# Moving the first pair's probability transposes in the sliding-window attention from TensorE and ScalarE to VectorE

A Trainium2 kernel in raw Bass, reviewed for correctness before it was run.

## The reference

~~~python
import jax, jax.numpy as jnp
from jax import lax
import numpy as np
D_MODEL = 2048
BATCH = 1
SEQ = 256
DEPTH = 1
CHUNK = 64
EPS = 1e-6
RET_HEADS = 8
RET_QK_DIM = D_MODEL // 16
RET_V_DIM = D_MODEL // 8
RET_QK_WIDTH = RET_HEADS * RET_QK_DIM
RET_V_WIDTH = RET_HEADS * RET_V_DIM
ROPE_BASE = 10000.0
ATT_HEAD_DIM = 64
ATT_Q_HEADS = D_MODEL // ATT_HEAD_DIM
ATT_KV_HEADS = ATT_Q_HEADS // 8
ATT_Q_WIDTH = ATT_Q_HEADS * ATT_HEAD_DIM
ATT_KV_WIDTH = ATT_KV_HEADS * ATT_HEAD_DIM
ATT_WINDOW = 128
WIN_CHUNKS = ATT_WINDOW // CHUNK
SPLITS = (RET_QK_WIDTH, RET_QK_WIDTH, RET_V_WIDTH, RET_V_WIDTH, ATT_Q_WIDTH, ATT_KV_WIDTH, ATT_KV_WIDTH)
IN_WIDTH = sum(SPLITS)
N_BRANCHES = 2
D_FF = 4 * D_MODEL
kernel_name = "hybrid_retention_swa_sink_gated_block"
def rms_norm(x, g):
    xf = x.astype(jnp.float32)
    y = xf * lax.rsqrt(jnp.mean(xf * xf, axis=-1, keepdims=True) + EPS)
    return (y * g.astype(jnp.float32)).astype(x.dtype)
def rotary(t, pos):
    half = t.shape[-1] // 2
    inv = ROPE_BASE ** (-jnp.arange(half, dtype=jnp.float32) / half)
    ang = pos[:, None] * inv[None, :]
    cos = jnp.cos(ang)[None, :, None, :]
    sin = jnp.sin(ang)[None, :, None, :]
    tf = t.astype(jnp.float32)
    t1, t2 = tf[..., :half], tf[..., half:]
    return jnp.concatenate([t1 * cos - t2 * sin, t1 * sin + t2 * cos], axis=-1)
def retention_chunkwise(q, k, v):
    b, s, h, dk = q.shape
    dv = v.shape[-1]
    nc = s // CHUNK
    log_gamma = jnp.log1p(-jnp.exp2(-5.0 - jnp.arange(h, dtype=jnp.float32)))
    qc = q.astype(jnp.float32).reshape(b, nc, CHUNK, h, dk)
    kc = (k.astype(jnp.float32) * dk ** -0.5).reshape(b, nc, CHUNK, h, dk)
    vc = v.astype(jnp.float32).reshape(b, nc, CHUNK, h, dv)
    pos = jnp.arange(CHUNK, dtype=jnp.float32)
    intra_decay = jnp.exp(log_gamma[:, None, None] * jnp.abs(pos[:, None] - pos[None, :]))
    scores = jnp.einsum('bnihd,bnjhd->bnhij', qc, kc) * intra_decay
    intra = jnp.einsum('bnhij,bnjhe->bnihe', scores, vc)
    k_decay = jnp.exp(log_gamma[:, None] * (CHUNK - 1 - pos)[None, :])
    kv = jnp.einsum('bnjhd,hj,bnjhe->nbhde', kc, k_decay, vc)
    chunk_decay = jnp.exp(log_gamma * CHUNK)[:, None, None]
    def step(state, kv_n):
        return state * chunk_decay + kv_n, state
    init = jnp.zeros((b, h, dk, dv), jnp.float32)
    _, states = lax.scan(step, init, kv)
    q_decay = jnp.exp(log_gamma[:, None] * (pos + 1.0)[None, :])
    inter = jnp.einsum('bnihd,hi,nbhde->bnihe', qc, q_decay, states)
    return (intra + inter).reshape(b, s, h, dv)
def sliding_window_gqa_sinks(q, k, v, sinks):
    b, s, hq, dh = q.shape
    hkv = k.shape[2]
    g = hq // hkv
    nc = s // CHUNK
    prev = WIN_CHUNKS - 1
    qc = q.reshape(b, nc, CHUNK, hkv, g, dh)
    def windows(t):
        tp = jnp.pad(t.reshape(b, nc, CHUNK, hkv, dh), ((0, 0), (prev, 0), (0, 0), (0, 0), (0, 0)))
        return jnp.concatenate([tp[:, i:i + nc] for i in range(WIN_CHUNKS)], axis=2)
    kw, vw = windows(k), windows(v)
    logits = jnp.einsum('bnqhgd,bnkhd->bhgnqk', qc, kw).astype(jnp.float32) * (dh ** -0.5)
    key_chunk = jnp.arange(nc)[:, None] - prev + jnp.arange(WIN_CHUNKS * CHUNK)[None, :] // CHUNK
    valid = (key_chunk >= 0)[:, None, :]
    logits = jnp.where(valid, logits, -jnp.inf)
    sink = sinks.astype(jnp.float32).reshape(hkv, g)[None, :, :, None, None, None]
    m = jnp.maximum(jnp.max(logits, axis=-1, keepdims=True), sink)
    p = jnp.exp(logits - m)
    p = p / (jnp.sum(p, axis=-1, keepdims=True) + jnp.exp(sink - m))
    out = jnp.einsum('bhgnqk,bnkhd->bnqhgd', p.astype(v.dtype), vw)
    return out.reshape(b, s, hq * dh)
def setup_inputs(seed: int = 0) -> dict:
    key = jax.random.key(seed)
    ks = jax.random.split(key, 14)
    f32 = jnp.float32
    def w(k, shape, fan_in):
        return jax.random.normal(k, shape, f32) * (fan_in ** -0.5)
    def gain(k, shape):
        return 1.0 + 0.02 * jax.random.normal(k, shape, f32)
    return {
        "x": jax.random.normal(ks[0], (BATCH, SEQ, D_MODEL), f32),
        "norm_mix_g": gain(ks[1], (DEPTH, D_MODEL)),
        "w_in": w(ks[2], (DEPTH, D_MODEL, IN_WIDTH), D_MODEL),
        "ret_norm_g": gain(ks[3], (DEPTH, RET_V_WIDTH)),
        "attn_sinks": 0.5 * jax.random.normal(ks[4], (DEPTH, ATT_Q_HEADS), f32),
        "w_ret_branch": w(ks[5], (DEPTH, RET_V_WIDTH, D_MODEL), RET_V_WIDTH),
        "w_attn_branch": w(ks[6], (DEPTH, ATT_Q_WIDTH, D_MODEL), ATT_Q_WIDTH),
        "w_gate": w(ks[7], (DEPTH, D_MODEL, N_BRANCHES * D_MODEL), D_MODEL),
        "w_out": w(ks[8], (DEPTH, D_MODEL, D_MODEL), D_MODEL),
        "norm_ffn_g": gain(ks[9], (DEPTH, D_MODEL)),
        "w_up": w(ks[10], (DEPTH, D_MODEL, D_FF), D_MODEL),
        "w_down": w(ks[11], (DEPTH, D_FF, D_MODEL), D_FF),
        "norm_final_g": gain(ks[12], (D_MODEL,)),
    }
def reference(x, norm_mix_g, w_in, ret_norm_g, attn_sinks, w_ret_branch, w_attn_branch,
              w_gate, w_out, norm_ffn_g, w_up, w_down, norm_final_g):
    b, s, _ = x.shape
    pos = jnp.arange(s, dtype=jnp.float32)
    offsets = np.cumsum(SPLITS)[:-1].tolist()
    for l in range(DEPTH):
        h = rms_norm(x, norm_mix_g[l])
        proj = jnp.einsum('bsd,de->bse', h, w_in[l])
        rq, rk, rv, rg, aq, ak, av = jnp.split(proj, offsets, axis=-1)
        rq = rotary(rq.reshape(b, s, RET_HEADS, RET_QK_DIM), pos)
        rk = rotary(rk.reshape(b, s, RET_HEADS, RET_QK_DIM), pos)
        ret = retention_chunkwise(rq, rk, rv.reshape(b, s, RET_HEADS, RET_V_DIM))
        ret = ret * lax.rsqrt(jnp.mean(ret * ret, axis=-1, keepdims=True) + EPS)
        ret = ret.reshape(b, s, RET_V_WIDTH) * ret_norm_g[l].astype(jnp.float32)
        ret = (jax.nn.silu(rg.astype(jnp.float32)) * ret).astype(x.dtype)
        y_ret = jnp.einsum('bse,ed->bsd', ret, w_ret_branch[l])
        att = sliding_window_gqa_sinks(aq.reshape(b, s, ATT_Q_HEADS, ATT_HEAD_DIM),
                                       ak.reshape(b, s, ATT_KV_HEADS, ATT_HEAD_DIM),
                                       av.reshape(b, s, ATT_KV_HEADS, ATT_HEAD_DIM),
                                       attn_sinks[l])
        y_att = jnp.einsum('bse,ed->bsd', att, w_attn_branch[l])
        gates = jax.nn.sigmoid(jnp.einsum('bsd,de->bse', h, w_gate[l]).astype(jnp.float32))
        g_ret, g_att = jnp.split(gates, N_BRANCHES, axis=-1)
        merged = (g_ret * y_ret.astype(jnp.float32) + g_att * y_att.astype(jnp.float32)).astype(x.dtype)
        x = x + jnp.einsum('bsd,de->bse', merged, w_out[l])
        h2 = rms_norm(x, norm_ffn_g[l])
        u = jnp.square(jax.nn.relu(jnp.einsum('bsd,df->bsf', h2, w_up[l])))
        x = x + jnp.einsum('bsf,fd->bsd', u, w_down[l])
    return rms_norm(x, norm_final_g)
_drawn_inputs = setup_inputs
def setup_inputs(seed=0):
    import zlib
    import numpy as np
    out = dict(_drawn_inputs(seed))
    spreads = {}
    factors = {'norm_mix_g': 3.837,
     'ret_norm_g': 22.49,
     'attn_sinks': 195.07,
     'norm_ffn_g': 11.478,
     'norm_final_g': 24.535}
    for name, (base, spread) in spreads.items():
        noise = np.random.default_rng([zlib.crc32(name.encode()), seed]).standard_normal(out[name].shape)
        drawn = base * np.exp(spread * noise) if base else spread * noise
        out[name] = __import__('jax').numpy.asarray(drawn.astype(out[name].dtype))
    for name, factor in factors.items():
        out[name] = (out[name] * factor).astype(out[name].dtype)
    return out
~~~

## The kernel before

This version passed the check below.

Parts that the change does not touch are left out, as marked.

~~~python
import concourse.bass as bass
from concourse import mybir
from contextlib import ExitStack
import numpy as np
P = 128
D = 2048
S = 256
TILES = S // P
COLS = 512
KCH = D // P
UNITS = 8
UCH = KCH // UNITS
SQ = 32
LOADS = 4
GROUPS = D // COLS
GCH = COLS // P
EPS = 1e-6
CHUNK = 64
NCHUNK = S // CHUNK
PAIRS = NCHUNK // 2
RET_HEADS = 8
RET_QK = D // 16
RET_V = D // 8
ATT_D = 64
KV_HEADS = 4
RET_COLS = S + (S - P)
ATT_SCALE = ATT_D ** -0.5
OFF_RQK = 0
OFF_RV = 2 * RET_HEADS * RET_QK
OFF_RG = OFF_RV + D
OFF_AQ = OFF_RG + D
OFF_AKV = OFF_AQ + D
SMALL = P + 2 * TILES * (RET_QK // 2) + 4 * KCH
KEYS = [(0, CHUNK, 0), (0, 2 * CHUNK, 0), (CHUNK, 2 * CHUNK, 1), (2 * CHUNK, 2 * CHUNK, 2)]
class Block:
    def __init__(self, first, step=0, j=0):
# ... lines 37 to 41 left out
        self.ffn = first >= FFN
        self.second = first == 1 and not later(j)
    def unit(self, u):
        return self.number * UNITS + (u + 1)
    def part(self, u):
        return self.number * UNITS + (u - 1)
    def low(self, u):
        return self.part(u)
def later(n):
    return not (type(n) is int and n == 0)
class Steps:
# ... lines 53 to 66 left out
LAST = 68
FFN = 37
ACT_COLS, DVE_COLS = 768, 640
WARM_UP = 10
OWN_STAGE1, OWN_STAGE2, OWN_STAGE3, OWN_STAGE4 = 12, 1, 1, 1
def build(nc, x, x_t, w_in, w_ret, w_att, w_gate, w_out, w_up, w_down, g_fin,
          small_c, decay_c, out):
    f32, f32r = mybir.dt.float32, mybir.dt.float32r
    ALU, ACT, AX = mybir.AluOpType, mybir.ActivationFunctionType, mybir.AxisListType
    ds = bass.ds
    ctx = ExitStack()
    with ctx:
        here = [(nc.sbuf_base + 63) // 64 * 64]
        def place(name, shape, dt, at=None):
            size = int(np.prod(shape[1:])) * 4
            if at is None:
                at = here[0]
                here[0] += (size + 31) // 32 * 32
            return nc.alloc_sbuf_tensor_at(name, shape, dt, offset=at)
        def sem(name):
            return ctx.enter_context(nc.semaphore(name))
        K = 1024
# ... lines 89 to 125 left out
        mhalf = place("mhalf", [P, 4], f32)
        mx = place("mx", [P, PAIRS, 8], f32)
        negm = place("negm", [P, PAIRS, 8], f32)
        esd = place("esd", [P, PAIRS, 8], f32)
        es = place("es", [P, PAIRS, 8], f32)
        sums = place("sums", [P, PAIRS, 8], f32)
        den = place("den", [P, PAIRS, 8], f32)
        rden = place("rden", [P, PAIRS, 8], f32)
        assert here[0] <= nc.sbuf_usable_end, here[0]
        xsq = place("xsq", [P, KCH, S], f32, at_b)
# ... lines 136 to 146 left out
        final = place("final", [P, TILES, D], f32, at_c)
        kT = place("kT", [P, KV_HEADS, S], f32, at_m)
        vwin = place("vwin", [P, 3, KV_HEADS, P], f32, at_m + 4 * K)
        prob = place("prob", [P, PAIRS, 2, 4, P], f32, at_f)
        probT = place("probT", [P, PAIRS, 2, 4, P], f32, at_c + 24 * K)
        acc = [ctx.enter_context(nc.psum_tensor(f"acc{i}", [P, TILES, COLS], f32)) for i in range(2)]
        banks = ctx.enter_context(nc.psum_tensor("banks", [P, PAIRS, 2, 4, P], f32))
        tps, pts = banks[:, 0].rearrange("p e b n -> p (e b n)").rearrange("p (m n) -> p m n", n=S), banks[:, 1]
        flat = "p a b -> p (a b)"
        rs_ps = [pts[:, 1].rearrange(flat), pts[:, 0].rearrange(flat)]
        score = [banks[:, pair] for pair in range(PAIRS)]
        attended = banks[:].rearrange("p a e b n -> p (a e) (b n)").rearrange("p c (h x q) -> p h x c q", h=2, q=CHUNK)
        out_ps = tps.rearrange("p (i t) e -> p i t e", t=TILES)
        raw_full = [sem(f"raw_full{s}") for s in range(LOADS)]
        hi_ready, lo_ready, unit_done = sem("hi_ready"), sem("lo_ready"), sem("unit_done")
        evacuated = [sem("evacuated0"), sem("evacuated1")]
        xt_full = [sem(f"xt_full{u}") for u in range(UNITS)]
        first_full, second_full = sem("first_full"), sem("second_full")
        even_full = [sem(f"even_full{s}") for s in range(1, LOADS)]
        second_hi, second_lo = sem("second_hi"), sem("second_lo")
        xt_gained, xt_hi = sem("xt_gained"), sem("xt_hi")
        half_hi, half_lo = sem("half_hi"), sem("half_lo")
        warm = sem("warm")
        gmix_full, const_full, fin_full = sem("gmix_full"), sem("const_full"), sem("fin_full")
        decay_full = sem("decay_full")
        xres_full = [sem(f"xres_full{j}") for j in range(GROUPS)]
        qk_turned = sem("qk_turned")
        turned_1 = sem("turned_1")
        group_keys = sem("group_keys")
        t_full, t_free = sem("t_full"), sem("t_free")
        ret_full, ret_read = sem("ret_full"), sem("ret_read")
        t_hi, first_half = sem("t_hi"), sem("first_half")
        hT_ready, retT_ready, h2T_ready = sem("hT_ready"), sem("retT_ready"), sem("h2T_ready")
        own = sem("own")
        mhalf_set, ms_ready = sem("mhalf_set"), sem("ms_ready")
        squared, sq_added, sq_full = sem("squared"), sem("sq_added"), sem("sq_full")
        pow_ready, rstd_ready = sem("pow_ready"), sem("rstd_ready")
        roper_set = sem("roper_set")
        keys_ready, vshift, vst_ready, rope_ready = sem("keys_ready"), sem("vshift"), sem("vst_ready"), sem("rope_ready")
        s_full, negm_ready, exp_done, p_ready = sem("s_full"), sem("negm_ready"), sem("exp_done"), sem("p_ready")
        pt_full, pt_ready, av_full, att_hi, att_lo = sem("pt_full"), sem("pt_ready"), sem("av_full"), sem("att_hi"), sem("att_lo")
        kst_ready, rs_full, ptr_ready = sem("kst_ready"), sem("rs_full"), sem("ptr_ready")
        v_hi_ready, ptr_set, ptr_hi_ready = sem("v_hi_ready"), sem("ptr_set"), sem("ptr_hi_ready")
        rssq_ready, rms_ready, rpow_ready, ret_ready = sem("rssq_ready"), sem("rms_ready"), sem("rpow_ready"), sem("ret_ready")
        rgate_ready, gated_ready = sem("rgate_ready"), sem("gated_ready")
        m_ready, u_ready = sem("m_ready"), sem("u_ready")
        x1_sq, ms2_ready, rstd2_ready = sem("x1_sq"), sem("ms2_ready"), sem("rstd2_ready")
        down_sq, ms3_ready, rstd3_ready = sem("down_sq"), sem("ms3_ready"), sem("rstd3_ready")
        tile_done, added, last_sq = sem("tile_done"), sem("added"), sem("last_sq")
        final_g, final_act, final_dve, stored = sem("final_g"), sem("final_act"), sem("final_dve"), sem("stored")
        T_K, T_Q = 0, 1
        T_STAGE3 = 0
        T_STAGE4 = T_STAGE3 + 4
# ... lines 200 to 203 left out
        def last_slot(part, u):
            ring = (whi, wlo)[part]
            return ring[:, u * UCH:(u + 1) * UCH, :] if u < UNITS // 2 else spare[part][:, u * UCH - KCH // 2:(u + 1) * UCH - KCH // 2, :]
        turned = buf[1][:].rearrange("p t (m n) -> p (t m) n", n=S)
        gained = buf[2][:, 1, 0:S]
# ... lines 209 to 225 left out
        def _(sp):
# ... lines 227 to 270 left out
            with sp.Fori(1, 4) as j:
                stage2(j)
            sp.wait_ge(av_full, KV_HEADS * PAIRS)
            sp.wait_ge(qk_turned, KV_HEADS)
            sp.dma_start(decay[:], decay_c).then_inc(decay_full, 16)
            stage3(0)
# ... lines 277 to 306 left out
        def _(pe):
            def gemm(B, hi, lo, u0, u1, among=None):
                for u in range(u0, u1):
                    if u == 0 and B.reused:
# ... lines 311 to 331 left out
            def scores(g, pair):
                n = g * PAIRS + pair
                if pair == 0:
                    pe.wait_ge(turned_1, g + (T_Q + 1))
                    pe.wait_ge(group_keys, g + 1)
                if later(g):
                    pe.wait_ge(att_lo, g)
                for e in range(2):
                    c = 2 * pair + e
                    k0, kn, _ = KEYS[c]
                    for m in range(2):
                        for h in range(2):
                            part = slice(h * 64, h * 64 + 64)
                            last = nc.tensor.matmul(score[pair][:, h, 2 * e + m, 0:kn], qT[part, c, 2 * m:2 * m + 2, :].rearrange("p a n -> p (a n)"),
                                                    keys[part, k0:k0 + kn], start=True, stop=True)
                last.then_inc(s_full, 1)
            def prob_transposes(g, pair):
                n = g * PAIRS + pair
                pe.wait_ge(p_ready, n + 1)
                for e in range(2):
                    for b in range(4):
                        last = nc.tensor.transpose(banks[:, pair, e, b, :], prob[:, pair, e, b, :], ident)
                last.then_inc(pt_full, 1)
            def attend(g, pair):
                if pair == 0:
                    pe.wait_ge(vst_ready, g + 1)
                pe.wait_ge(pt_ready, g * PAIRS + pair + 1)
                for e in range(2):
                    for h in range(2):
                        part = slice(h * 64, h * 64 + 64)
                        last = nc.tensor.matmul(banks[part, pair, e, 2 * h:2 * h + 2, :].rearrange(flat), vst[:, KEYS[2 * pair + e][2], part],
                                                probT[:, pair, e, 2 * h:2 * h + 2, :].rearrange(flat), start=True, stop=True)
                last.then_inc(av_full, 1)
            pe.wait_ge(warm, 1)
            for _ in range(WARM_UP):
                nc.tensor.matmul(pts[:, 0, 0, :], mix[:, 0, 0:P], mix[:, 0, 0:P], start=True, stop=True)
            def second_chunk(a, b):
                for t in range(TILES):
                    last = nc.tensor.matmul(paired(acc[0][:, t, :]), a[:, 1, t * P:(t + 1) * P], halves_in_turn(b[:, 1, :]),
                                            start=False, stop=False)
                return last
            pe.wait_ge(first_full, 16)
            pe.wait_ge(xt_gained, 1)
            for t in range(TILES):
                nc.tensor.matmul(paired(acc[0][:, t, :]), gained[:, t * P:(t + 1) * P], halves_in_turn(raw[:, 0, :]),
                                 start=True, stop=False)
            pe.wait_ge(second_hi, 2)
            second_chunk(ta_hi, whi)
            pe.wait_ge(second_lo, 1)
            second_chunk(ta_lo, whi)
            pe.wait_ge(second_lo, 2)
            second_chunk(ta_hi, wlo).then_inc(unit_done, 1)
            for u in range(1, UNITS):
                pe.wait_ge(hT_ready, u)
                gemm(Block(0), ta_hi, ta_lo, u, u + 1)
            pe.wait_ge(hT_ready, UNITS)
            def tail_a(g, B, hi, lo):
                gemm(B, hi, lo, 0, 6)
                prob_transposes(g, 0)
                prob_transposes(g, 1)
                gemm(B, hi, lo, 6, 8)
            def tail_r(g, B, hi, lo, u):
                attend(g, 0)
                attend(g, 1)
                gemm(B, hi, lo, 0, u)
            def stage1(j, first):
                A, R = Block(B1, 2, j), Block(B1 + 1, 2, j)
                if first:
                    gemm(A, ta_hi, ta_lo, 0, 2)
                    gemm(A, ta_hi, ta_lo, 2, 3, sums_of_squares)
                    gemm(A, ta_hi, ta_lo, 3, 8)
                    pe.wait_ge(const_full, 32)
                else:
                    tail_a(j - 1, A, ta_hi, ta_lo)
                if first:
                    gemm(R, ta_hi, ta_lo, 0, 5)
                else:
                    tail_r(j - 1, R, ta_hi, ta_lo, 5)
                scores(j, 0)
                scores(j, 1)
                gemm(R, ta_hi, ta_lo, 5, 8)
            def sums_of_squares():
                pe.wait_ge(sq_added, 2)
                for t in range(TILES):
                    for h in range(2):
# ... lines 417 to 429 left out
            def stage3(j, first):
                V, G = Block(B3, 2, j), Block(B3 + 1, 2, j)
# ... lines 432 to 460 left out
            def stage4(j, first):
                gemm(Block(B4, 2, j), ta_hi, ta_lo, 0, 8)
                if first:
# ... lines 464 to 468 left out
                    gemm(Block(B4 + 1), tb_hi, tb_lo, 7, 8)
                else:
                    gemm(Block(B4 + 1, 2, j), tb_hi, tb_lo, 0, 8)
            stage4(0, True)
# ... lines 473 to 484 left out
            def stage6(q, first, last=False):
                B = [Block(B6 + i, 8, q) for i in range(8)]
                if first:
# ... lines 488 to 492 left out
                    gemm(B[0], ta_hi, ta_lo, 7, 8)
                else:
                    gemm(B[0], ta_hi, ta_lo, 0, 8)
                for i in range(1, 5):
                    hi, lo = (ta_hi, ta_lo) if i < 4 else (tb_hi, tb_lo)
                    if i == 4:
                        pe.wait_ge(t_free, q * 4 + (T_STAGE6 + 3))
# ... lines 500 to 506 left out
                for i in range(5, 8):
                    if i == 7 and last:
                        gemm_by_tile(Block(LAST))
                    else:
                        gemm(B[i], tb_hi, tb_lo, 0, 8)
            def gemm_by_tile(B):
# ... lines 513 to 530 left out
        def _(act):
# ... lines 532 to 557 left out
            def exps(g, pair):
                n = g * PAIRS + pair
                act.wait_ge(negm_ready, n + 1)
                for e in range(2):
                    kn = KEYS[2 * pair + e][1]
                    for b in range(4):
                        at = slice(4 * e + b, 4 * e + b + 1)
                        nc.scalar.activation(prob[:, pair, e, b, 0:kn], score[pair][:, b // 2, 2 * e + b % 2, 0:kn], ACT.Exp, scale=ATT_SCALE,
                                             bias=negm[:, pair, at], accum_out=sums[:, pair, at])
                nc.scalar.activation(es[:, pair], esd[:, pair], ACT.Exp).then_inc(exp_done, 1)
            def probs_out(g, pair):
                n = g * PAIRS + pair
                act.wait_ge(pt_full, n + 1)
                nc.scalar.activation(probT[:, pair], banks[:, pair], ACT.Copy).then_inc(pt_ready, 1)
            def attended_hi(g):
                act.wait_ge(av_full, g * PAIRS + PAIRS)
                for h in range(2):
                    part = slice(h * 64, h * 64 + 64)
# ... lines 576 to 583 left out
            B = Block(0)
# ... lines 585 to 590 left out
            act.wait_ge(xt_full[0], 16)
            nc.scalar.activation(ta_hi[:, 1, :], xt[:, 1, :], ACT.Copy, scale=gmix[:, 1:2]).then_inc(second_hi, 1)
            act.wait_ge(second_full, 16)
            nc.scalar.activation(whi[:, 1, :], raw[:, 1, :], ACT.Copy).then_inc(second_hi, 1)
            hi_of_x(1)
            act.wait_ge(raw_full[0], 16)
            for k in range(UCH, 2 * UCH):
                nc.scalar.activation(whi[:, k, :], raw[:, k, :], ACT.Copy).then_inc(half_hi, 1)
            for u in range(2, UNITS):
                hi_of_x(u)
                if u < 4:
                    act.wait_ge((even_full[0], raw_full[1])[u - 2], 16)
                    k = u * UCH
                    nc.scalar.activation(whi[:, k, :], raw[:, k, :], ACT.Copy).then_inc(half_hi, 1)
                    nc.scalar.activation(whi[:, k + 1, :], raw[:, k + 1, :], ACT.Copy).then_inc(hi_ready, 1)
                else:
                    split(B, u, u + 1)
            nc.scalar.activation(ta_hi[:, 0, :], xt[:, 0, :], ACT.Copy, scale=gmix[:, 0:1]).then_inc(xt_hi, 1)
            def tail_a(g, B):
                split(B, 0, 1)
                exps(g, 0)
                split(B, 1, 2)
                exps(g, 1)
                split(B, 2, 8)
            def tail_r(g, B, between):
                split(B, 0, 2)
                probs_out(g, 0)
                probs_out(g, 1)
                split(B, 2, 4)
                between()
                attended_hi(g)
            def stage1(j, first):
                A, R = Block(B1, 2, j), Block(B1 + 1, 2, j)
                if first:
                    split(A, 0, 2)
                    for h in range(2):
                        half = slice(h * (KCH // 2), (h + 1) * (KCH // 2))
                        nc.scalar.activation(xsq[:, half, :], xt[:, half, :], ACT.Square).then_inc(squared, 1)
                        split(A, 2 + h, 3 + h)
                    split(A, 4, 7)
                    act.wait_ge(rstd_ready, 1)
                    act.wait_ge(unit_done, Block(0).unit(UNITS - 1))
                    kd = buf[1][:].rearrange("p t (g e d) -> p t g e d", e=2, d=ATT_D)
                    vd = vwin[:].rearrange("p w g (e d) -> p w g e d", e=2)
                    kv = [acc[0][:, t, :].rearrange("p (g d s) -> p s g d", s=2, d=ATT_D) for t in range(TILES)]
                    twice = [(t, e) for t in range(TILES) for e in range(2)]
                    for t, e in twice:
                        last = nc.scalar.activation(kd[:, t, :, e, :], kv[t][:, 0], ACT.Copy, scale=rstd[:, t:t + 1])
                    last.then_inc(keys_ready, 1)
                    split(A, 7, 8)
                    for t, e in twice:
                        last = nc.scalar.activation(vd[:, 2 * t, :, e, :], kv[t][:, 1], ACT.Copy, scale=rstd[:, t:t + 1])
                    last.then_inc(evacuated[0], 1)
# ... lines 644 to 646 left out
                    split(R, 0, 4)
                else:
                    tail_a(j - 1, A)
                def queries_out():
# ... lines 651 to 653 left out
                if first:
# ... lines 655 to 659 left out
                    last.then_inc(roper_set, 1)
                else:
                    tail_r(j - 1, R, queries_out)
                    split(R, 4, 8)
# ... lines 664 to 672 left out
            with act.Fori(1, 4) as j:
                G, A = Block(B2, 2, j), Block(B2 + 1, 2, j)
# ... lines 675 to 693 left out
            def stage3(j, first):
                V, G = Block(B3, 2, j), Block(B3 + 1, 2, j)
                if first:
                    split(V, 0, 8)
                    act.wait_ge(qk_turned, KV_HEADS)
                else:
                    tail3(j - 1, V)
                    act.wait_ge(rs_full, j * 2)
# ... lines 702 to 717 left out
            def stage4(j, first):
                G, R = Block(B4, 2, j), Block(B4 + 1, 2, j)
                if first:
                    tail3(3, G)
                else:
                    split(G, 0, 8)
                    hi_from_turned(j + (T_STAGE4 - 1), tc_hi, j - 1)
# ... lines 725 to 728 left out
                if first:
                    act.wait_ge(retT_ready, 4)
                else:
                    act.wait_ge(evacuated[0], R.turn)
                scaled(G, buf[2], ACT.Tanh, rstd_half).then_inc(evacuated[1], 1)
# ... lines 734 to 743 left out
            for j in range(GROUPS + 1):
                B = Block(B5 + j)
# ... lines 746 to 752 left out
                if j == 0:
                    hi_from_turned(T_STAGE4 + 3, tc_hi, 3)
                else:
                    hi_from_gained(T_STAGE5 + j - 1, buf[2], ta_hi, j - 1)
                split(B, 7, 8)
            def stage6(q, first, last=False):
                B = [Block(B6 + i, 8, q) for i in range(8)]
# ... lines 760 to 764 left out
                for i in range(1, 5):
                    split(B[i], 0, 4)
                    if first and i == 1:
                        act.wait_ge(rstd2_ready, 1)
                    else:
                        act.wait_ge(t_full, q * 4 + (T_STAGE6 + i - 1))
                    squared_relu(B[i - 1])
                    split(B[i], 4, 8)
                    hi_from_turned(q * 4 + (T_STAGE6 + i - 1), tb_hi, i - 1)
                for i in range(5, 8):
                    if i == 7 and last:
                        split_last(B[i])
                    else:
                        split(B[i], 0, 4)
                        split(B[i], 4, 5)
# ... lines 780 to 809 left out
        def _(dve):
            V_ = nc.vector
            mine = Steps(own)
            def split(B, u0, u1):
                for u in range(u0, u1):
                    dve.wait_ge(hi_ready, B.part(u))
                    s = u * UCH % (KCH // 2)
                    V_.tensor_tensor(wlo[:, s:s + UCH, :], raw[:, u * UCH:(u + 1) * UCH, :],
                                     whi[:, s:s + UCH, :].bitcast(f32), ALU.subtract).then_inc(lo_ready, 1)
            pieces = [(i, o) for i in range(0, P, SQ) for o in range(0, P, SQ)]
            def turn(src, dst, n0, n1, done=None):
                for i, o in pieces[n0:n1]:
                    last = V_.transpose(dst(i, o), src[i:i + SQ, :, :, o:o + SQ])
                if done:
                    last.then_inc(done, 1)
            def by_chunk(src):
                return src.rearrange("p t (m f) -> p m t f", f=P)
            def to_tokens(dst):
                dst = dst.rearrange("p m (t n) -> p m t n", n=P)
                return lambda i, o: dst[o:o + SQ, :, :, i:i + SQ]
            def to_queries(i, o):
                at = i % CHUNK
                return qT[o:o + SQ].rearrange("p (t c) m n -> p m t c n", t=TILES)[:, :, :, i // CHUNK, at:at + SQ]
            def split_and_turn(B, u0, u1, before, src, ready, n):
                dve.wait_ge(ready, n)
                dve.wait_ge(t_free, before)
                for u in range(u0, u1):
                    at = [16 * (u - u0 + i) // (u1 - u0) for i in range(2)]
                    turn(by_chunk(src), to_tokens(turned), at[0], at[1], t_full if u == u1 - 1 else None)
                    split(B, u, u + 1)
            def turn_among(B, before, src, ready, n, order=((3, 0, 7), (4, 7, 10), (5, 10, 14))):
                dve.wait_ge(ready, n)
                dve.wait_ge(t_free, before)
                for u, n0, n1 in order:
                    turn(by_chunk(src), to_tokens(turned), n0, n1)
                    split(B, u, u + 1)
                turn(by_chunk(src), to_tokens(turned), 14, 16, t_full)
# ... lines 847 to 862 left out
            B = Block(0)
# ... lines 864 to 871 left out
            dve.wait_ge(xt_full[0], 16)
            V_.tensor_scalar(gained, xt[:, 0, :], gmix[:, 0:1], None, ALU.mult).then_inc(xt_gained, 1)
            dve.wait_ge(second_hi, 1)
            lo_of_chunk(1).then_inc(second_lo, 1)
# ... lines 876 to 881 left out
            for u in range(2, UNITS):
                lo_of_x(u, u)
                if u < 4:
# ... lines 885 to 888 left out
                    V_.tensor_tensor(wlo[:, k + 1, :], raw[:, k + 1, :], whi[:, k + 1, :].bitcast(f32), ALU.subtract).then_inc(lo_ready, 1)
                else:
                    split(B, u, u + 1)
            dve.wait_ge(xt_hi, UNITS)
# ... lines 893 to 895 left out
            for a in range(2):
                for h in range(2):
                    there = nsink[a * 64:(a + 1) * 64, :].rearrange("p (g h m) -> p g h m", h=2, m=2)[:, :, h, :]
                    here_ = sink[h * 64:(h + 1) * 64, :].rearrange("p (g m a) -> p g m a", m=2, a=2)[:, :, :, a]
                    mine.step(V_.tensor_scalar(there, here_, -1.0, None, ALU.mult))
            def maxima(g, pair):
                n = g * PAIRS + pair
                dve.wait_ge(s_full, n + 1)
                for e in range(2):
                    mine.step(V_.tensor_reduce(mx[:, pair, 4 * e:4 * e + 4].rearrange("p (h m) -> p h m", h=2),
                                               score[pair][:, :, 2 * e:2 * e + 2, 0:KEYS[2 * pair + e][1]], AX.X, ALU.max))
                mine.wait(dve)
                sinks = nsink[:, ds(g * 4, 4)].unsqueeze(1).to_broadcast([P, 2, 4])
                of_pair = [a[:, pair].rearrange("p (e b) -> p e b", e=2) for a in (mx, negm, esd)]
                mine.step(V_.scalar_tensor_tensor(of_pair[1], of_pair[0], -ATT_SCALE, sinks, ALU.mult, ALU.min))
                mine.wait(dve)
                V_.tensor_tensor(of_pair[2], of_pair[1], sinks, ALU.subtract).then_inc(negm_ready, 1)
            def normalise(g, pair):
                n = g * PAIRS + pair
                dve.wait_ge(exp_done, n + 1)
                mine.step(V_.tensor_tensor(den[:, pair], sums[:, pair], es[:, pair], ALU.add))
                mine.wait(dve)
                mine.step(V_.reciprocal(rden[:, pair], den[:, pair]))
                if pair == 0:
                    mine.step(V_.memset(prob[:, 0, 0, :, KEYS[0][1]:P], 0.0))
                mine.wait(dve)
                whole = prob[:, pair].rearrange("p e b n -> p (e b) n")
                V_.tensor_tensor(whole, whole, rden[:, pair].unsqueeze(2).to_broadcast([P, 8, P]), ALU.mult).then_inc(p_ready, 1)
            def attended_lo(g):
                dve.wait_ge(att_hi, g + 1)
                for h in range(2):
                    part = slice(h * 64, h * 64 + 64)
                    hi, lo = [a[part, ds(g * GCH, GCH), :].rearrange("p x (c q) -> p x c q", q=CHUNK) for a in (tb_hi, tb_lo)]
                    last = V_.tensor_tensor(lo, attended[part, h], hi.bitcast(f32), ALU.subtract)
                last.then_inc(att_lo, 1)
            def rotate(g, B, between):
                dve.wait_ge(unit_done, B.unit(UNITS - 1))
                dve.wait_ge(roper_set, 1)
                half = RET_QK // 2
                v = acc[B.parity][:].rearrange("p t (h x d b) -> p t x b h d", x=2, d=half, b=2)
                cos, sin = [[roper[:, a, t].unsqueeze(1).unsqueeze(2).to_broadcast([P, 2, 2, half]) for t in range(TILES)]
                            for a in range(2)]
                o = rotated[:, ds(g, 1)].rearrange("p a t (h x d) -> p (a t) h x d", x=2, d=half)
                tmp = [b[:].rearrange("p t (h d) -> p t h d", d=half)[:, :, 4 * i:4 * i + 4, :]
                       for b in (buf[2], buf[3]) for i in range(2)]
                for t in range(TILES):
                    if t:
                        split(between, 4, 5)
                    part = [a[:, t].rearrange("p (b h) d -> p b h d", b=2) for a in tmp]
                    V_.tensor_tensor(part[0], v[:, t, 0], cos[t], ALU.mult)
                    V_.tensor_tensor(part[1], v[:, t, 1], sin[t], ALU.mult)
                    V_.tensor_tensor(part[2], v[:, t, 1], cos[t], ALU.mult)
                    last = V_.tensor_tensor(part[3], v[:, t, 0], sin[t], ALU.mult)
                mine.step(last)
                mine.wait(dve)
                V_.tensor_tensor(o[:, :, :, 0, :], tmp[0], tmp[1], ALU.subtract).then_inc(evacuated[0], 1)
                V_.tensor_tensor(o[:, :, :, 1, :], tmp[2], tmp[3], ALU.add).then_inc(rope_ready, 1)
            def turn_rotated(g, n0, n1):
                dve.wait_ge(rope_ready, g + 1)
                turn(by_chunk(rotated[:, g]), to_tokens(qkT[:, 4 * g:4 * g + 4, :]),
                     n0, n1, qk_turned if n1 == len(pieces) else None)
            def tail_a(g, B, R):
                split(B, 0, 1)
                normalise(g, 0)
                split(B, 1, 2)
                normalise(g, 1)
                split(B, 2, 4)
                rotate(g, R, B)
                split(B, 5, 8)
            def tail_r(g, B):
                split(B, 0, 4)
            def stage1(j, first):
                A, R = Block(B1, 2, j), Block(B1 + 1, 2, j)
                if first:
                    split(A, 0, 2)
                    for h in range(2):
                        half = slice(h * (KCH // 2), (h + 1) * (KCH // 2))
                        dve.wait_ge(squared, h + 1)
                        for n in (4, 2):
                            lower, upper = [xsq[:, half.start + i * n:half.start + (i + 1) * n, :] for i in range(2)]
                            mine.step(V_.tensor_tensor(lower, lower, upper, ALU.add))
                            mine.wait(dve)
                        V_.tensor_tensor(sq_sums[:, h, :], xsq[:, half.start, :], xsq[:, half.start + 1, :],
                                         ALU.add).then_inc(sq_added, 1)
                        split(A, 2 + h, 3 + h)
                    dve.wait_ge(sq_full, 1)
                    V_.tensor_scalar(msq[:, 0:2], pts[:, 1, 0:TILES, 0], 1.0 / D, EPS, ALU.mult, ALU.add).then_inc(ms_ready, 1)
                    split(A, 4, 5)
                    dve.wait_ge(pow_ready, 1)
                    V_.tensor_scalar(rstd_half[:], rstd[:], 0.5, None, ALU.mult).then_inc(rstd_ready, 1)
                    split(A, 5, 7)
                    dve.wait_ge(keys_ready, 1)
                    turn(by_chunk(buf[1][:]), to_tokens(kT[:]), 0, 4)
                    turn(by_chunk(buf[1][:]), to_tokens(kT[:]), 4, 8)
                    split(A, 7, 8)
# ... lines 991 to 993 left out
                    split(R, 2, 4)
                else:
                    tail_a(j - 1, A, Block(B1 + 1, 2, j - 1))
                    tail_r(j - 1, R)
# ... lines 998 to 1015 left out
            def gated_attention(j):
                B = Block(B2 + 1, 2, j)
# ... lines 1018 to 1086 left out
            def stage3(j, first):
                V, G = Block(B3, 2, j), Block(B3 + 1, 2, j)
                if first:
# ... lines 1090 to 1093 left out
                    split(G, 0, 2)
                else:
                    tail3(j - 1, V)
                    after3(j - 1, G)
# ... lines 1098 to 1107 left out
            def merge(j):
                B = Block(B4 + 1, 2, j)
# ... lines 1110 to 1116 left out
            def stage4(j, first):
                G, R = Block(B4, 2, j), Block(B4 + 1, 2, j)
                if first:
                    tail3(3, G)
                    after3(3, R)
                else:
                    split(G, 0, 4)
                    merge(j - 1)
# ... lines 1125 to 1144 left out
            for j in range(GROUPS + 1):
                B = Block(B5 + j)
                split(B, 0, 3)
                if j == 0:
                    merge(3)
                else:
                    dve.wait_ge(xres_full[j - 1], 16)
                    add_residual(Block(B5 + j - 1), j - 1)
                if j == 0:
                    turn_among(B, T_STAGE4 + 3, buf[3][:], m_ready, 4)
                    split(B, 6, 7)
                    lo_from_turned(8, tc_hi, tc_lo, 3)
                else:
                    prev = Block(B5 + j - 1)
                    turn_among(B, T_STAGE5 + j - 1, mix[:, :, (j - 1) * COLS:j * COLS],
# ... lines 1160 to 1167 left out
            def stage6(q, first, last=False):
                B = [Block(B6 + i, 8, q) for i in range(8)]
# ... lines 1170 to 1179 left out
                for i in range(5, 8):
                    if i == 7 and last:
                        split_last(B[i])
                    else:
                        split(B[i], 0, 3)
                    if not first:
# ... lines 1186 to 1205 left out
            for t in range(TILES):
# ... lines 1207 to 1217 left out
                for h in range(2):
                    cols = slice(ACT_COLS + h * DVE_COLS, ACT_COLS + (h + 1) * DVE_COLS)
                    V_.tensor_scalar(final[:, t, cols], final[:, t, cols], rstd3[:, t:t + 1], None, ALU.mult).then_inc(final_dve, 1)
        @block.gpsimd
        def _(pool):
# ... lines 1223 to 1228 left out
            for g in range(KV_HEADS):
                if g:
                    pool.wait_ge(s_full, g * PAIRS)
                nc.gpsimd.tensor_copy(keys[:], kT[:, g, :]).then_inc(group_keys, 1)
                if g:
                    pool.wait_ge(av_full, g * PAIRS)
                nc.gpsimd.tensor_copy(vst[:], vwin[:, :, g, :]).then_inc(vst_ready, 1)
            for j in range(4):
# ... lines 1237 to 1243 left out
def constants():
    half = RET_QK // 2
    inv = (np.float32(10000.0) ** (-np.arange(half, dtype=np.float32) / np.float32(half))).astype(np.float32)
    ang = np.arange(S, dtype=np.float32)[:, None] * inv[None, :]
    cs = np.stack([np.cos(ang), np.sin(ang)]).astype(np.float32)
    rope = np.ascontiguousarray(cs.reshape(2, TILES, P, half).transpose(2, 0, 1, 3))
    n = np.arange(S)
    lg = np.log1p(-np.exp2(-5.0 - np.arange(RET_HEADS)))
    full = np.exp(lg[:, None, None] * np.abs(n[:, None] - n[None, :])) * RET_QK ** -0.5
    full = full * (n[:, None] // CHUNK <= n[None, :] // CHUNK)
    decay = np.concatenate([full[:, :P, :], full[:, P:, P:]], axis=2).transpose(1, 0, 2)
    return np.eye(P, dtype=np.float32), rope, np.ascontiguousarray(decay.astype(np.float32))
def kernel(x, norm_mix_g, w_in, ret_norm_g, attn_sinks, w_ret_branch, w_attn_branch, w_gate, w_out,
# ... lines 1257 to 1274 left out
    for name, a in given.items():
        arrays["in_" + name] = np.ascontiguousarray(a)
        args[name] = nc.dram_tensor("in_" + name, a.shape, mybir.dt.float32, kind="ExternalInput").ap()
    out = nc.dram_tensor("out_0", (S, D), mybir.dt.float32, kind="ExternalOutput").ap()
# ... lines 1279 to 1282 left out
~~~

## The change

For each group of heads, the softmax probabilities of chunk pair 0 are now transposed by VectorE in 32×32 blocks straight from `prob` into `probT`. They no longer go through TensorE transposes into PSUM and a ScalarE copy back. The sixteen block moves are spread between the weight splits of `tail_a`, and a new semaphore `p_turned` tells TensorE that pair 0 is ready. Pair 1 keeps the old path, so TensorE and ScalarE each do half of their former transpose work per group.

~~~diff
--- before.py
+++ after.py
@@ -169,9 +169,9 @@
         warm = sem("warm")
         gmix_full, const_full, fin_full = sem("gmix_full"), sem("const_full"), sem("fin_full")
         decay_full = sem("decay_full")
         xres_full = [sem(f"xres_full{j}") for j in range(GROUPS)]
-        qk_turned = sem("qk_turned")
+        qk_turned, p_turned = sem("qk_turned"), sem("p_turned")
         turned_1 = sem("turned_1")
         group_keys = sem("group_keys")
         t_full, t_free = sem("t_full"), sem("t_free")
         ret_full, ret_read = sem("ret_full"), sem("ret_read")
@@ -354,9 +354,12 @@
                 last.then_inc(pt_full, 1)
             def attend(g, pair):
                 if pair == 0:
                     pe.wait_ge(vst_ready, g + 1)
-                pe.wait_ge(pt_ready, g * PAIRS + pair + 1)
+                if pair == 0:
+                    pe.wait_ge(p_turned, g + 1)
+                else:
+                    pe.wait_ge(pt_ready, g + 1)
                 for e in range(2):
                     for h in range(2):
                         part = slice(h * 64, h * 64 + 64)
                         last = nc.tensor.matmul(banks[part, pair, e, 2 * h:2 * h + 2, :].rearrange(flat), vst[:, KEYS[2 * pair + e][2], part],
@@ -386,9 +389,8 @@
                 gemm(Block(0), ta_hi, ta_lo, u, u + 1)
             pe.wait_ge(hT_ready, UNITS)
             def tail_a(g, B, hi, lo):
                 gemm(B, hi, lo, 0, 6)
-                prob_transposes(g, 0)
                 prob_transposes(g, 1)
                 gemm(B, hi, lo, 6, 8)
             def tail_r(g, B, hi, lo, u):
                 attend(g, 0)
@@ -613,9 +615,8 @@
                 exps(g, 1)
                 split(B, 2, 8)
             def tail_r(g, B, between):
                 split(B, 0, 2)
-                probs_out(g, 0)
                 probs_out(g, 1)
                 split(B, 2, 4)
                 between()
                 attended_hi(g)
@@ -920,8 +921,13 @@
                     mine.step(V_.memset(prob[:, 0, 0, :, KEYS[0][1]:P], 0.0))
                 mine.wait(dve)
                 whole = prob[:, pair].rearrange("p e b n -> p (e b) n")
                 V_.tensor_tensor(whole, whole, rden[:, pair].unsqueeze(2).to_broadcast([P, 8, P]), ALU.mult).then_inc(p_ready, 1)
+            def turn_probs(g, n0, n1):
+                dve.wait_ge(p_ready, g * PAIRS + 1)
+                if later(g):
+                    dve.wait_ge(av_full, g * PAIRS)
+                turn(prob[:, 0], lambda i, o: probT[o:o + SQ, 0, :, :, i:i + SQ], n0, n1, p_turned if n1 == len(pieces) else None)
             def attended_lo(g):
                 dve.wait_ge(att_hi, g + 1)
                 for h in range(2):
                     part = slice(h * 64, h * 64 + 64)
@@ -958,11 +964,17 @@
                 split(B, 0, 1)
                 normalise(g, 0)
                 split(B, 1, 2)
                 normalise(g, 1)
-                split(B, 2, 4)
+                split(B, 2, 3)
+                turn_probs(g, 0, 5)
+                split(B, 3, 4)
                 rotate(g, R, B)
-                split(B, 5, 8)
+                split(B, 5, 6)
+                turn_probs(g, 5, 10)
+                split(B, 6, 7)
+                turn_probs(g, 10, 16)
+                split(B, 7, 8)
             def tail_r(g, B):
                 split(B, 0, 4)
             def stage1(j, first):
                 A, R = Block(B1, 2, j), Block(B1 + 1, 2, j)
~~~

## The check

The check is the build for the chip, then a run in the instruction-level simulator with its race detector on. The run must end, and the outputs must be finite and agree with the reference within bounds. The ways it can end:

A. it passes
B. a data race: two accesses to the same memory (SBUF, PSUM or DRAM) that nothing orders, a PSUM bank conflict among them
C. a semaphore race: a wait that different increments can meet, or an increment or clear that is not ordered with a wait and can change what the wait sees
D. deadlock or hang: instructions wait on each other for ever, whether the build finds the cycle, the simulator stops, or the run times out
E. NaN or inf turns up in an output or on the way
F. wrong values: finite, but they differ from the reference by more than the check allows
G. a read of memory that was never written or still holds another tile's data, or an access out of bounds
H. the build refuses the kernel: no space, an operand or instruction that the hardware rules do not allow, or a check of the builder such as low-precision accumulation
I. the chip stops the program with an error

## The review, before the run

**Counts of `pt_full` (least trusted).** The only visible producer is `last.then_inc(pt_full, 1)` at the end of `prob_transposes`. Before the change, TensorE's `tail_a` called it for both pairs, so `pt_full` rose by 2 per group. After it, only `prob_transposes(g, 1)` remains, so `pt_full` is g + 1 after group g.

The consumer is `probs_out`, which the diff leaves alone: `n = g * PAIRS + pair` and `act.wait_ge(pt_full, n + 1)`. It is now called only as `probs_out(g, 1)`, so it waits for 2g + 2. For the four groups the needed values are 2, 4, 6, 8, and the supplied values are 1, 2, 3, 4.

Group 0, engine by engine:
- TensorE runs `prob_transposes(0, 1)`, which leaves `pt_full` = 1. It finishes the gemm, and `attend(0, 0)` passes on `p_turned` ≥ 1. It then reaches `attend(0, 1)`, which waits `pe.wait_ge(pt_ready, g + 1)`, that is 1.
- ScalarE runs `split(B, 0, 2)` and then `probs_out(0, 1)`, which waits for `pt_full` ≥ 2.
- `pt_ready` comes only from the activation after that wait. The second `pt_full` increment comes only from `prob_transposes(1, 1)`, which TensorE issues after `attend(0, 1)`.

Each engine waits on the other. A hidden extra increment is not plausible: the earlier version's waits matched its two increments per group exactly. The wait in `attend` was recounted to g + 1 for one `pt_ready` per group, but the matching wait on `pt_full` was not.

**`pt_ready`.** One increment per group against g + 1 is the right count, if ScalarE got that far.

**`p_ready`.** `normalise` still increments it twice per group. `prob_transposes(g, 1)` waits for 2g + 2 and `turn_probs` for 2g + 1. Both are right.

**`p_turned`.** It rises once per group, on the piece range ending at 16. `attend(g, 0)` waits for g + 1. The ranges 0–5, 5–10 and 10–16 cover all sixteen blocks once.

**Order inside VectorE.** `turn_probs(g, 10, 16)` needs unit 6 of the block's hi split, which ScalarE does in `tail_a` without needing `attend`. The wait on `unit_done` in `rotate` concerns the previous R block. No cycle here.

**`probT[:, 0]` reuse.** VectorE waits `dve.wait_ge(av_full, g * PAIRS)`, so both `attend` calls of group g − 1 have finished reading. With a loop variable `later(g)` is true, and the wait at g = 0 is for 0.

**First write of `probT` at `at_c + 24 * K`.** It now comes somewhat earlier and from VectorE. The aliases are in omitted lines, which leaves a small race doubt.

**`prob[:, 0]` reuse.** `exps(g + 1, 0)` waits for `negm_ready`, which VectorE raises in `maxima` after its in-order transposes of group g.

**`banks[:, 0]`.** `attend(g, 0)` overwrites the scores after `p_turned`. That follows `p_ready` and `exp_done`, so ScalarE's and VectorE's score reads are done.

**Layout.** The source is `src[i:i+SQ, :, :, o:o+SQ]` and the destination `probT[o:o+SQ, 0, :, :, i:i+SQ]`, both [32, 2, 4, 32]. Each block is transposed and also moved to its swapped position. That gives the full 128×128 transpose, which the Trainium skill's VectorE page says DVE does not do in one instruction. The rank matches the existing `turn` uses.

**Uninitialised reads.** `prob[:, 0, 0, :, 64:128]` is zeroed in `normalise` before `p_ready`.

**Semaphore number.** One more is added to a list well below the 256 per core that the skill's overview gives.

**Numerics.** The same fp32 values are moved, with no new arithmetic.

Chances: A 2%, B 2%, C 1%, D 92%, E 0.5%, F 0.5%, G 1%, H 1%, I 0%.

Forecast: D

## The result

The version deadlocked.

~~~text
DeadlockException: Deadlock detected!
simulate(): machine quiescent with 35 timeline(s) still parked — deadlock:
  core 0 I-10228: parked on SemWait { wait: SyncWait { sync_type: semaphore, id: 169, ant_name: Some("av_full"), wait_mode: sem_ge_imm, wait_value: Some(2), wait_reg: None }, receive_overhead_ns: 35 }
  core 0 I-10230: parked on DeviceAcquire { device: Engine { engine: Pool, component: WAIT_STAGE }, role: OTHER, parts: DeviceParts { mask: 65535, mode: 0 } }
  core 0 I-10232: parked on DeviceAcquire { device: Engine { engine: Pool, component: WAIT_STAGE }, role: OTHER, parts: DeviceParts { mask: 65535, mode: 0 } }
  core 0 I-10234: parked on DeviceAcquire { device: Engine { engine: Pool, component: WAIT_STAGE }, role: OTHER, parts: DeviceParts { mask: 65535, mode: 0 } }
  core 0 I-10236: parked on DeviceAcquire { device: Engine { engine: Pool, component: WAIT_STAGE }, role: OTHER, parts: DeviceParts { mask: 65535, mode: 0 } }
  core 0 I-10238: parked on DeviceAcquire { device: Engine { engine: Pool, component: WAIT_STAGE }, role: OTHER, parts: DeviceParts { mask: 65535, mode: 0 } }
  core 0 I-10240: parked on DeviceAcquire { device: Engine { engine: Pool, component: WAIT_STAGE }, role: OTHER, parts: DeviceParts { mask: 65535, mode: 0 } }
  core 0 I-10242: parked on DeviceAcquire { device: Engine { engine: Pool, component: WAIT_STAGE }, role: OTHER, parts: DeviceParts { mask: 65535, mode: 0 } }
  core 0 I-10244: parked on DeviceAcquire { device: Engine { engine: Pool, component: WAIT_STAGE }, role: OTHER, parts: DeviceParts { mask: 65535, mode: 0 } }
  core 0 I-1435: parked on DeviceAcquire { device: Engine { engine: PE, component: WAIT_STAGE }, role: OTHER, parts: DeviceParts { mask: 65535, mode: 0 } }
  core 0 I-1435: parked on SemWait { wait: SyncWait { sync_type: semaphore, id: 168, ant_name: Some("pt_ready"), wait_mode: sem_ge_reg, wait_value: None, wait_reg: Some("PE_PE___fori_1284_i_snap_1287") }, receive_overhead_ns: 29 }
  core 0 I-1436: parked on DeviceAcquire { device: Engine { engine: PE, component: WAIT_STAGE }, role: OTHER, parts: DeviceParts { mask: 65535, mode: 0 } }
  core 0 I-1437: parked on DeviceAcquire { device: Engine { engine: PE, component: WAIT_STAGE }, role: OTHER, parts: DeviceParts { mask: 65535, mode: 0 } }
  core 0 I-1438: parked on DeviceAcquire { device: Engine { engine: PE, compone
~~~

## The repair

A later version passed the same check. Against the failing version:

~~~diff
--- before.py
+++ after.py
@@ -562,20 +562,19 @@
                 act.wait_ge(negm_ready, n + 1)
                 for e in range(2):
                     kn = KEYS[2 * pair + e][1]
                     for b in range(4):
                         at = slice(4 * e + b, 4 * e + b + 1)
                         nc.scalar.activation(prob[:, pair, e, b, 0:kn], score[pair][:, b // 2, 2 * e + b % 2, 0:kn], ACT.Exp, scale=ATT_SCALE,
                                              bias=negm[:, pair, at], accum_out=sums[:, pair, at])
                 nc.scalar.activation(es[:, pair], esd[:, pair], ACT.Exp).then_inc(exp_done, 1)
             def probs_out(g, pair):
-                n = g * PAIRS + pair
-                act.wait_ge(pt_full, n + 1)
+                act.wait_ge(pt_full, g + 1)
                 nc.scalar.activation(probT[:, pair], banks[:, pair], ACT.Copy).then_inc(pt_ready, 1)
             def attended_hi(g):
                 act.wait_ge(av_full, g * PAIRS + PAIRS)
                 for h in range(2):
                     part = slice(h * 64, h * 64 + 64)
                     to = tb_hi[part, ds(g * GCH, GCH), :]
                     last = nc.scalar.activation(to.rearrange("p x (c q) -> p x c q", q=CHUNK), attended[part, h], ACT.Copy)
                 last.then_inc(att_hi, 1)
             act.dma_start(small[:, gmix_at], small_c[:, gmix_at]).then_inc(gmix_full, 16)
~~~

## Why

The fault is a count left over from two transposes per group. After the change, of the two transpose calls TensorE's `tail_a` keeps only `prob_transposes(g, 1)`, whose last line is `last.then_inc(pt_full, 1)`. So `pt_full` rises by one per group instead of two. On ScalarE, `probs_out` still computes `n = g * PAIRS + pair` and waits with `act.wait_ge(pt_full, n + 1)`. With only `probs_out(g, 1)` left, the wait is for 2g + 2, that is 2, 4, 6 and 8. The supply after each group is 1, 2, 3 and 4.

The waits in code order, for group 0:

1. TensorE, `tail_a`: it runs `prob_transposes(0, 1)`, and `pt_full` becomes 1.
2. TensorE, `tail_r`, which comes next: `attend(0, 0)` passes on `vst_ready` and `p_turned`. `attend(0, 1)` then stops at `pe.wait_ge(pt_ready, g + 1)`.
3. ScalarE, `tail_r`: after `split(B, 0, 2)`, `probs_out(0, 1)` waits for `pt_full` to reach 2. The activation that carries `.then_inc(pt_ready, 1)` stands after that wait.

The second increment of `pt_full` belongs to `prob_transposes(1, 1)`. That call is in the next trip's `tail_a`, behind `attend(0, 1)` in TensorE's order. So TensorE waits for ScalarE's `pt_ready`, and ScalarE waits for an increment that TensorE has yet to issue.

The message fits. On PE, I-1435 is parked on `pt_ready` with a value taken from a loop register. In `stage1` the group is j − 1, so g + 1 is j itself, which agrees with a wait held in a loop register.

The GpSimd instruction I-10228 is parked on `av_full` with value 2. That is `pool.wait_ge(av_full, g * PAIRS)` at g = 1, before the second group's `vst` copy. `attend(0, 1)` owes the second increment. This places the stop in group 0, the trip j = 1. The other Pool entries shown are queued at that engine's wait stage.

The printed list breaks off before any ScalarE entry, so its wait on `pt_full` is not seen there. It is read from the code.

The repair replaces the wait by `act.wait_ge(pt_full, g + 1)`. Group g's increment of `pt_full` is now number g + 1, so the wait is met exactly when that group's pair-1 transposes have completed. It still orders the read of `banks[:, pair]` after them. This cures the fault: the dependency is kept, and only the miscounted value changes. Removing the line that set `n` is only a tidy-up, since nothing else in `probs_out` used it. Nothing else changes in the repair.

The later version passed with the new VectorE path untouched. So the block moves in `turn_probs`, `p_turned` and the reuse of `probT` were not at fault under this check. Putting `prob_transposes(g, 0)` back only to restore the old count is not run.

## On a chip

The fault would hang a chip as well, because TensorE and ScalarE would each wait on a semaphore that nothing still able to run can raise. This rests on the code, and on the Trainium skill's page on debugging hangs, which lists an unsatisfiable set of semaphore waits as a cause of kernel hangs and describes how such an execute ends in a timeout. No run on a chip is shown.

## The review in hindsight

The review was right in both cause and letter. The step that decided it was counting the visible producer of `pt_full` after the removed call, giving 1, 2, 3, 4, and then reading the unchanged `probs_out`, which asks for 2, 4, 6, 8. It then placed the missing increment in `prob_transposes(1, 1)`, behind `attend(0, 1)` on TensorE. That turned a wrong count into a proven cycle rather than a late wait.

It also judged it not plausible that a left-out line adds to `pt_full`, since the earlier version's waits matched two increments per group exactly. The repair and the parked `pt_ready` wait agree with this. No real flaw appears in the steps that carry the forecast.

## What to carry to other kernels

When a change removes one of several calls that increment a semaphore, recount every wait on that semaphore, including those in functions the diff does not touch. Here `pt_ready` was recounted and `pt_full`, one step earlier in the same chain, was not. Tabulate increments supplied against values awaited for each trip. Where supply falls short, look up where the next increment stands in its engine's order: if it is behind something that depends on the waiter, the kernel deadlocks.
